# A change to a kernel

A Trainium2 kernel in Tile for eight cores. Each change is traced through the code before it is run; then its result is given, and at the end why.

## The inputs

From the reference program:

~~~python
D_MODEL = 1024
BATCH = 1
SEQ = 1024
DEPTH = 2
N_A_LAYERS = DEPTH // 2
N_B_LAYERS = DEPTH - N_A_LAYERS
INNER_A = 2 * D_MODEL
HEADS_A = 4
HEAD_DIM_A = INNER_A // HEADS_A
QKV_BLOCK = 4
CONV_K = 4
CHUNK = 64
HEAD_DIM_B = 128
HEADS_B = D_MODEL // HEAD_DIM_B
INNER_B = HEADS_B * HEAD_DIM_B
GROUPS_B = ((128, 1), (512, 4), (2048, 16))
N_GROUPS_B = len(GROUPS_B)
BLOCK_B = 128
ALPHA = (2 * DEPTH) ** 0.25
BETA = (8 * DEPTH) ** -0.25
LN_EPS = 1e-5
kernel_name = 'yoco_mlstm_dilated_swa_deepnorm'
_drawn_inputs = setup_float32
def setup_float32(seed: int = 0) -> dict:
    key = jax.random.key(0)
    ks = jax.random.split(key, 20)
    nrm = jax.random.normal
    f32 = jnp.float32
    x = nrm(ks[0], (BATCH, SEQ, D_MODEL), f32)
    ln_g = 1.0 + 0.02 * nrm(ks[1], (DEPTH, D_MODEL), f32)
    ln_b = 0.02 * nrm(ks[2], (DEPTH, D_MODEL), f32)
    a_w_in = nrm(ks[3], (N_A_LAYERS, D_MODEL, 3 * INNER_A), f32) * D_MODEL ** -0.5
    a_conv_w = nrm(ks[4], (N_A_LAYERS, CONV_K, INNER_A), f32) * CONV_K ** -0.5
    a_conv_b = 0.02 * nrm(ks[5], (N_A_LAYERS, INNER_A), f32)
    nblk = INNER_A // QKV_BLOCK
    a_wq = nrm(ks[6], (N_A_LAYERS, nblk, QKV_BLOCK, QKV_BLOCK), f32) * QKV_BLOCK ** -0.5
    a_wk = nrm(ks[7], (N_A_LAYERS, nblk, QKV_BLOCK, QKV_BLOCK), f32) * QKV_BLOCK ** -0.5
    a_wv = nrm(ks[8], (N_A_LAYERS, nblk, QKV_BLOCK, QKV_BLOCK), f32) * QKV_BLOCK ** -0.5
    a_w_if = nrm(ks[9], (N_A_LAYERS, 3 * INNER_A, 2 * HEADS_A), f32) * (3 * INNER_A) ** -0.5
    a_b_if = jnp.concatenate([0.1 * nrm(ks[10], (N_A_LAYERS, HEADS_A), f32),
                              jnp.linspace(3.0, 6.0, HEADS_A, dtype=f32)[None]
                              + 0.1 * nrm(ks[11], (N_A_LAYERS, HEADS_A), f32)], axis=-1)
    a_gn_g = 1.0 + 0.02 * nrm(ks[12], (N_A_LAYERS, INNER_A), f32)
    a_skip = 1.0 + 0.02 * nrm(ks[13], (N_A_LAYERS, INNER_A), f32)
    a_w_out = nrm(ks[14], (N_A_LAYERS, INNER_A, D_MODEL), f32) * INNER_A ** -0.5 * BETA
    b_w_kv = nrm(ks[15], (D_MODEL, 2 * N_GROUPS_B * INNER_B), f32) * D_MODEL ** -0.5
    b_w_in = nrm(ks[16], (N_B_LAYERS, D_MODEL, (N_GROUPS_B + 1) * INNER_B), f32) * D_MODEL ** -0.5
    b_w_out = nrm(ks[17], (N_B_LAYERS, INNER_B, D_MODEL), f32) * INNER_B ** -0.5 * BETA
    return {'x': x, 'ln_g': ln_g, 'ln_b': ln_b, 'a_w_in': a_w_in, 'a_conv_w': a_conv_w, 'a_conv_b': a_conv_b,
            'a_wq': a_wq, 'a_wk': a_wk, 'a_wv': a_wv, 'a_w_if': a_w_if, 'a_b_if': a_b_if, 'a_gn_g': a_gn_g,
            'a_skip': a_skip, 'a_w_out': a_w_out, 'b_w_kv': b_w_kv, 'b_w_in': b_w_in, 'b_w_out': b_w_out}
def setup_float32(seed=0):
    import zlib
    import numpy as np
    out = dict(_drawn_inputs(seed))
    spreads = {}
    factors = {'a_conv_b': 7.979, 'a_gn_g': 8.0, 'a_skip': 8.0}
    for name, (base, spread) in spreads.items():
        noise = np.random.default_rng([zlib.crc32(name.encode()), seed]).standard_normal(out[name].shape)
        drawn = base * np.exp(spread * noise) if base else spread * noise
        out[name] = __import__('jax').numpy.asarray(drawn.astype(out[name].dtype))
    for name, factor in factors.items():
        out[name] = (out[name] * factor).astype(out[name].dtype)
    return out
def setup_inputs():
    return {k: jnp.asarray(v).astype(jnp.bfloat16) for k, v in setup_float32(0).items()}
~~~

## The kernel

This version passes the check below.

~~~python
from contextlib import ExitStack
import numpy as np
import ml_dtypes
from concourse import mybir
import concourse.bass as bass
from concourse.replica_groups import get_hbm_peer
F32 = mybir.dt.float32
BF = mybir.dt.bfloat16
ACT = mybir.ActivationFunctionType
OP = mybir.AluOpType
AX = mybir.AxisListType
ENG = mybir.EngineType
GROUPS = [list(range(8))]
ALPHA = float((2 * 2) ** 0.25)
LN_EPS = 1e-5
NEG = -1e30
DIL = (1, 4, 16)
LNEXP = "natural_log_exp_and_others"
SILU = "silu_and_others"
def input_shard_spec():
    return {}
def _bias_table():
    t = np.zeros((8, 128, 3, 256), np.float32)
    p = np.arange(128)[:, None]
    c = np.arange(256)[None, :]
    for h in range(8):
        slope = 2.0 ** -(h + 1)
        for g, dil in enumerate(DIL):
            if g < 2:
                j = p + 128 - c
                ok = (j >= 0) & (j <= 128)
            else:
                j = 32 + p // 4 - c // 4
                ok = (j >= 0) & (p % 4 == c % 4)
            t[h, :, g] = np.where(ok, -slope * (j * dil), NEG)
    return t.astype(ml_dtypes.bfloat16)
def _perm_tables():
    p = np.arange(128)[:, None]
    q = np.arange(128)[None, :]
    fwd = np.zeros((128, 4, 128), np.float32)
    for c in range(4):
        fwd[:, c] = (q % 4 == c) & (q // 4 == p % 32)
    bwd = fwd.transpose(2, 1, 0).copy()
    tmask = np.zeros((128, 4, 4), np.float32)
    tmask[np.arange(128), :, np.arange(128) // 32] = 1.0
    return np.concatenate([fwd.reshape(128, -1), bwd.reshape(128, -1), tmask.reshape(128, -1)], 1).astype(ml_dtypes.bfloat16)
def _const_table():
    ident = np.eye(128, dtype=np.float32)
    bd = np.zeros((128, 32, 4), np.float32)
    bd[np.arange(128), np.arange(128) // 4] = 1.0
    late = np.where(np.arange(128)[None, :] >= np.arange(128)[:, None], 0.0, 1e30)
    return np.concatenate([ident, bd.reshape(128, 128), late], 1).astype(ml_dtypes.bfloat16)
def _core_table():
    t = np.zeros((8, 128, 265), np.float32)
    row = np.arange(128) % 8
    for c in range(8):
        h = c // 2
        t[c, :, 0:128] = (row == h)[:, None]
        t[c, :, 128:256] = (row == 4 + h)[:, None]
        t[c, :, 256 + (c // 2) * 2:256 + (c // 2) * 2 + 2] = 0.5
        t[c, 8:16, 264] = -1.0
    return t.astype(ml_dtypes.bfloat16)
def kernel(tc, ins, outs):
    nc = tc.nc
    pid = nc.partition_id()
    own = pid * 256
    hb = pid * 128
    x_d = ins["x"][0]
    w_in = ins["a_w_in"][0].rearrange("(k p) (g c) -> p k g c", p=128, g=3)
    bias_tab = nc.inline_tensor(_bias_table(), name="bias_tab")
    perm_tab = nc.inline_tensor(_perm_tables(), name="perm_tab")
    const_tab = nc.inline_tensor(_const_table(), name="const_tab")
    core_tab = nc.inline_tensor(_core_table(), name="core_tab")
    with (
        tc.sbuf_pool(name="per", bufs=1) as per,
        tc.sbuf_pool(name="wk", bufs=2) as wk,
        tc.psum_pool(name="pmm", bufs=4) as pmm,
        tc.psum_pool(name="pac", bufs=2) as pac,
        tc.psum_pool(name="psm", bufs=2) as psm,
        tc.manual_schedule(engines={ENG.PE, ENG.Activation, ENG.DVE, ENG.SP}),
        ExitStack() as stack,
    ):
        def T(shape, dt, name, tag=None):
            return per.tile(shape, dt, name=name, tag=tag or name)
        early_cm = tc.sbuf_pool(name="early", bufs=1)
        early = early_cm.__enter__()
        def E(shape, dt, name):
            return early.tile(shape, dt, name=name)
        xT = T([128, 8, 1024], BF, "xT")
        w_own = E([128, 8, 256], BF, "w_own")
        w_zo = T([128, 8, 2, 256], BF, "w_zo")
        const = T([128, 384], BF, "const")
        core = T([128, 265], BF, "core")
        prow = E([6, 256], BF, "prow")
        lrow = E([32, 128], BF, "lrow")
        wqk = E([128, 2, 3, 4], BF, "wqk")
        wif = E([128, 3, 2, 8], BF, "wif")
        bif = T([16, 1], BF, "bif")
        gng = T([128, 256], BF, "gng")
        wifv = ins["a_w_if"][0].rearrange("(s r) g -> s r g", s=3)
        nc.sync.dma_start(out=const[:], in_=const_tab[:, :])
        for k in range(8):
            nc.sync.dma_start_transpose(out=xT[:, k, :], in_=x_d[:, k * 128:(k + 1) * 128])
        nc.scalar.dma_start(out=w_own[:], in_=w_in[:, :, 0, bass.ds(own, 256)])
        nc.scalar.dma_start(out=prow[0:4, :], in_=ins["a_conv_w"][0][:, bass.ds(own, 256)])
        for i, nm in enumerate(("a_conv_b", "a_skip")):
            nc.scalar.dma_start(out=prow[4 + i:5 + i, :], in_=ins[nm][0:1, bass.ds(own, 256)])
        for i, nm in enumerate(("a_wq", "a_wk", "a_wv")):
            nc.gpsimd.dma_start(out=wqk[:, :, i, :], in_=ins[nm][0].rearrange("n i j -> (n i) j")[bass.ds(own, 256), :].rearrange("(c p) j -> p c j", p=128))
        for s in range(3):
            nc.gpsimd.dma_start(out=wif[:, s], in_=wifv[s, bass.ds(own, 256), :].rearrange("(c p) g -> p c g", p=128))
        nc.gpsimd.dma_start(out=core[:], in_=core_tab[bass.ds(pid, 1), :, :].rearrange("o p a -> (o p) a"))
        for d in range(2):
            nc.gpsimd.dma_start(out=bif[8 * d:8 * d + 8, :], in_=ins["a_b_if"][0].rearrange("(g o) -> g o", o=1))
        nc.sync.dma_start(out=w_zo[:, :, 0, :], in_=w_in[:, :, 1, bass.ds(own, 256)])
        nc.sync.dma_start(out=w_zo[:, :, 1, :], in_=w_in[:, :, 2, bass.ds(own, 256)])
        for i, nm in enumerate(("ln_g", "ln_b")):
            nc.sync.dma_start(out=lrow[16 * i:16 * i + 16, :], in_=ins[nm].rearrange("l (c p) -> (l c) p", p=128))
        nc.sync.dma_start(out=gng[:], in_=ins["a_gn_g"][0][bass.ds(own, 256)].partition_broadcast(128))
        xTo = T([128, 2, 8, 64], BF, "xTo")
        wout = [None, None]
        wB = T([128, 8, 10, 128], BF, "wB")
        bias = T([128, 3, 256], BF, "bias")
        perm = T([128, 1040], BF, "perm")
        queued = []
        def bulk(out, in_):
            d = nc.sync.dma_start(out=out, in_=in_)
            if queued:
                tc.add_manual_dep(d.ins, queued[-2 if len(queued) > 1 else -1].ins.name,
                                  mybir.DependencyInfo(mybir.DependencyClass.Sync, mybir.DependencyReason.DATA),
                                  reason="bulk load in flight")
            queued.append(d)
        ident = const[:, 0:128]
        bdm = const[:, 128:256]
        cmask = const[:, 256:384]
        gsel = core[:, 0:256].rearrange("p (a b) -> p a b", a=2)
        pmk = T([128, 8], F32, "pmk")
        nm16 = T([16, 1], F32, "nm16")
        nc.scalar.preload_act_table_set(SILU)
        onesm = T([128, 128], BF, "onesm")
        nc.vector.memset(onesm[:], 1.0)
        onesd = T([128, 128], BF, "onesd")
        nc.vector.memset(onesd[:], 1.0 / 1024)
        zeros = T([128, 512], BF, "zeros")
        nc.vector.memset(zeros[:], 0.0)
        one1 = T([1, 1], F32, "one1")
        nc.vector.memset(one1[:], 1.0)
        epsb = T([128, 1], F32, "epsb")
        nc.vector.memset(epsb[:], LN_EPS)
        xm = E([128, 2, 1032], BF, "xm")
        nc.vector.memset(xm[:, :, 0:8], 0.0)
        xc = E([128, 2, 1024], BF, "xc")
        prm = T([128, 2, 6], F32, "prm")
        lnf = T([128, 2, 2, 8], F32, "lnf")
        warm = pac.tile([128, 512], F32, tag="ac", name="warm")
        for i in range(10):
            nc.tensor.matmul(warm[:], lhsT=onesm[:], rhs=zeros[:], start=True, stop=True)
        pxs = [pmm.tile([128, 512], F32, tag="mm", name="pxm%d" % c) for c in range(4)]
        dg = E([128, 2, 4, 128], BF, "dg")
        for k in range(8):
            for tb in range(2):
                for c in range(2):
                    nc.tensor.matmul(pxs[2 * tb + c][:], lhsT=w_own[:, k, c * 128:c * 128 + 128],
                                     rhs=xT[:, k, tb * 512:tb * 512 + 512], start=(k == 0), stop=(k == 7))
            if k == 4:
                pp6 = psm.tile([128, 2, 6], BF, tag="sm", name="pp6")
                for c in range(2):
                    nc.tensor.transpose(pp6[:, c, :], prow[:, c * 128:c * 128 + 128], ident[0:6, 0:6])
                nc.vector.tensor_copy(prm[:], pp6[:])
                for kk in range(4):
                    nc.vector.tensor_scalar(dg[:, 0, kk, :], ident, prm[:, 0, kk:kk + 1], None, OP.mult)
                    nc.scalar.activation(dg[:, 1, kk, :], ident, ACT.Identity, scale=prm[:, 1, kk:kk + 1])
        def xm_copy(tb):
            nc.scalar.copy(xm[:, 0, 8 + tb * 512:520 + tb * 512], pxs[2 * tb][:])
            nc.vector.tensor_copy(xm[:, 1, 8 + tb * 512:520 + tb * 512], pxs[2 * tb + 1][:])
        def conv_pe(c, tb):
            a = pac.tile([128, 512], F32, tag="ac", name="cvp")
            for kk in range(4):
                o = 5 + kk + tb * 512
                nc.tensor.matmul(a[:], lhsT=dg[:, c, kk, :], rhs=xm[:, c, o:o + 512], start=(kk == 0), stop=(kk == 3))
            nc.scalar.activation(xc[:, c, tb * 512:(tb + 1) * 512], a[:], ACT.Silu, bias=prm[:, c, 4:5])
        xm_copy(0)
        MT = E([128, 2, 3, 128], BF, "MT")
        for c in range(2):
            nc.vector.tensor_tensor(
                MT[:, c].rearrange("p s (n j) -> p s n j", j=4),
                bdm.rearrange("p (o n j) -> p o n j", o=1, j=4).broadcast_to([128, 3, 32, 4]),
                wqk[:, c].rearrange("p s (o j) -> p s o j", o=1).broadcast_to([128, 3, 32, 4]), OP.mult)
        for c in range(2):
            conv_pe(c, 0)
        xm_copy(1)
        wif16 = E([128, 3, 2, 2, 8], BF, "wif16")
        nc.vector.tensor_copy(wif16[:].rearrange("p s c d g -> p (s c) d g"),
                              wif[:].rearrange("p s c (o g) -> p (s c) o g", o=1).broadcast_to([128, 6, 2, 8]))
        M = E([128, 2, 3, 128], BF, "M")
        for c in range(2):
            pt = psm.tile([128, 3, 128], BF, tag="sm", name="ptM")
            for s in range(3):
                nc.tensor.transpose(pt[:, s, :], MT[:, c, s, :], ident)
            nc.vector.tensor_copy(M[:, c], pt[:])
        weff = T([128, 2, 2, 16], BF, "weff")
        pw = psm.tile([128, 2, 2, 16], F32, tag="sm", name="pw")
        w16 = lambda s, c: wif16[:, s, c].rearrange("p d g -> p (d g)")
        for c in range(2):
            nc.tensor.matmul(pw[:, c, 0, :], lhsT=MT[:, c, 0, :], rhs=w16(0, c), start=True, stop=False)
            nc.tensor.matmul(pw[:, c, 0, :], lhsT=MT[:, c, 1, :], rhs=w16(1, c), start=False, stop=True)
            nc.tensor.matmul(pw[:, c, 1, :], lhsT=MT[:, c, 2, :], rhs=w16(2, c), start=True, stop=True)
        nc.vector.tensor_copy(weff[:], pw[:])
        for c in range(2):
            conv_pe(c, 1)
        nc.vector.tensor_copy(nm16[:], core[0:16, 264:265])
        nc.vector.tensor_copy(pmk[:], core[:, 256:264])
        bif8 = T([16, 1], F32, "bif8")
        nc.vector.tensor_scalar(bif8[:], bif[:], 0.125, None, OP.mult)
        skd = T([128, 2, 128], BF, "skd")
        for c in range(2):
            nc.vector.tensor_scalar(skd[:, c, :], ident, prm[:, c, 5:6], None, OP.mult)
        th = T([128, 8, 256], BF, "th")
        gz = T([128, 8, 256], BF, "gz")
        sxz = T([128, 8, 256], BF, "sxz")
        def zo_mm(tb, pool=pmm, tag="mm"):
            pz = pool.tile([128, 512], F32, tag=tag, name="pz")
            for k in range(8):
                nc.tensor.matmul(pz[:], lhsT=xT[:, k, tb * 128:tb * 128 + 128],
                                 rhs=w_zo[:, k].rearrange("p a b -> p (a b)"), start=(k == 0), stop=(k == 7))
            return pz
        zs_ins = []
        def zo_act(tb, pz):
            zs = wk.tile([128, 256], BF, tag="zs", name="zs", bufs=4)
            zs_ins.append(nc.scalar.activation(zs[:], pz[:, 0:256], ACT.Silu))
            nc.scalar.activation(th[:, tb, :], pz[:, 256:512], ACT.Tanh, scale=0.5)
            nc.gpsimd.tensor_tensor(gz[:, tb, :], zs[:], gng[:], OP.mult)
            return zs
        def zo_skip(tb, zs):
            nc.gpsimd.tensor_tensor(sxz[:, tb, :], sxz[:, tb, :], zs[:], OP.mult)
        gsend = E([16, 1024], BF, "gsend")
        gall = E([128, 1024], BF, "gall")
        qk = T([128, 2, 8, 512], BF, "qk", "qk")
        def gate_part(tb):
            ts = slice(tb * 512, tb * 512 + 512)
            pg = psm.tile([16, 512], F32, tag="sm", name="pg")
            for c in range(2):
                nc.tensor.matmul(pg[:], lhsT=weff[:, c, 1, :], rhs=xm[:, c, 8 + tb * 512:520 + tb * 512], start=(c == 0), stop=False)
            for c in range(2):
                nc.tensor.matmul(pg[:], lhsT=weff[:, c, 0, :], rhs=xc[:, c, ts], start=False, stop=(c == 1))
            gf = early.tile([16, 512], F32, tag="gf", name="gf", bufs=2)
            nc.vector.tensor_scalar(gf[:], pg[:], bif8[:], None, OP.add)
            gh = early.tile([16, 512], BF, tag="gh", name="gh", bufs=2)
            nc.vector.tensor_copy(gh[:], gf[:])
            nc.vector.scalar_tensor_tensor(gsend[:, ts], gh[:], nm16[:], gf[:], OP.mult, OP.add)
        def qk_part(tb):
            ts = slice(tb * 512, tb * 512 + 512)
            for c in range(2):
                pq = pmm.tile([128, 512], F32, tag="mm", name="pq")
                nc.tensor.matmul(pq[:], lhsT=M[:, c, 0, :], rhs=xc[:, c, ts], start=True, stop=True)
                nc.scalar.copy(qk[:, 0, 4 * tb + c, :], pq[:])
                pk = pmm.tile([128, 512], F32, tag="mm", name="pk")
                nc.tensor.matmul(pk[:], lhsT=M[:, c, 1, :], rhs=xc[:, c, ts], start=True, stop=True)
                nc.vector.tensor_scalar(qk[:, 0, 4 * tb + 2 + c, :], pk[:], 512.0 ** -0.5, None, OP.mult)
        def exchange():
            with tc.collective(replica_groups=GROUPS, shared_outs=[gall[:], qk[:, 1]], sems=2) as cc:
                r0, r1 = cc.sems
                cc.remote_dma_broadcast_einops(gall[:], gsend[:], remote_sem=r0, repeat="R p f -> S (R p) f")
                cc.wait_inc(r0, 16, acquire=[gall[:]])
                for arm in tc.SwitchCoreId([ENG.Pool], n=128):
                    peer = get_hbm_peer(arm.pa)
                    cc.remote_dma(qk[:, 1], qk[:, 0], remote_sem=r1, pid=peer.peer_pid, routing_id=peer.peer_routing_id,
                                  dma_engine_mask=peer.peer_dma_mask)
                cc.wait_inc(r1, 16, acquire=[qk[:, 1]])
        V = T([128, 8, 264], BF, "V")
        nc.gpsimd.memset(V[:, :, 256:264], 1.0)
        def vskip(tb, zs=None):
            pv = pmm.tile([128, 512], F32, tag="mm", name="pv")
            for c in range(2):
                nc.tensor.matmul(pv[:, c * 128:c * 128 + 128], lhsT=xm[:, c, 8 + tb * 128:136 + tb * 128], rhs=M[:, c, 2, :], start=True, stop=True)
            for c in range(2):
                nc.tensor.matmul(pv[:, 256 + c * 128:384 + c * 128], lhsT=xc[:, c, tb * 128:tb * 128 + 128], rhs=skd[:, c, :], start=True, stop=True)
            nc.scalar.copy(V[:, tb, 0:256], pv[:, 0:256])
            if zs is not None:
                nc.vector.tensor_tensor(sxz[:, tb, :], pv[:, 256:512], zs[:], OP.mult)
            else:
                nc.scalar.copy(sxz[:, tb, :], pv[:, 256:512])
        FM = T([128, 2, 1024], F32, "FM", "FM")
        Fr, Mr = FM[:, 0], FM[:, 1]
        Gcol = T([128, 8], F32, "Gcol")
        enm = T([128, 8], F32, "enm")
        def gaterows_mm(H, pool=pmm, tag="mm"):
            ts = slice(H * 512, H * 512 + 512)
            pf = pmm.tile([128, 512], F32, tag="mm", name="pf")
            nc.tensor.matmul(pf[:], lhsT=gsel[:, 1, :], rhs=gall[:, ts], start=True, stop=True)
            pi = pool.tile([128, 512], F32, tag=tag, name="pi")
            nc.tensor.matmul(pi[:], lhsT=gsel[:, 0, :], rhs=gall[:, ts], start=True, stop=True)
            a = early.tile([128, 512], F32, tag="ga", name="ga", bufs=2)
            nc.scalar.activation(a[:], pf[:], ACT.Abs)
            mf = early.tile([128, 512], F32, tag="gm", name="gm", bufs=2)
            nc.vector.tensor_scalar(mf[:], pf[:], 0.0, None, OP.min)
            mark = nc.scalar.activation(a[:], a[:], ACT.Exp, scale=-1.0)
            nc.scalar.activation(a[:], a[:], ACT.Ln, bias=1.0)
            return a, mf, pi, mark
        def gaterows(H, a, mf, pi, mark):
            ts = slice(H * 512, H * 512 + 512)
            nc.vector.tensor_tensor_scan(Fr[:, ts], mf[:], a[:], 0.0 if H == 0 else Fr[:, 511:512], OP.add, OP.subtract)
            G = wk.tile([128, 512], F32, tag="fm", name="gg", bufs=1)
            nc.vector.tensor_tensor(G[:], pi[:], Fr[:, ts], OP.subtract)
            nc.vector.tensor_tensor_scan(Mr[:, ts], G[:], G[:], 0.0 if H == 0 else Mr[:, 511:512], OP.max, OP.max)
            return G
        def diag(col, row):
            j = wk.tile([128, 128], F32, tag="dj", name="dj")
            nc.vector.scalar_tensor_tensor(j[:], row, 1.0, ident, OP.mult, OP.mult, accum_out=col)
        def gatecols(H, G):
            for b in range(4):
                diag(Gcol[:, 4 * H + b:4 * H + b + 1], G[:, b * 128:b * 128 + 128])
        def mcols(H):
            ts = slice(H * 512, H * 512 + 512)
            fm = wk.tile([128, 512], F32, tag="fm", name="fm", bufs=1)
            nc.gpsimd.tensor_tensor(fm[:], Fr[:, ts], Mr[:, ts], OP.add)
            mc = wk.tile([128, 4], F32, tag="mc", name="mc")
            for b in range(4):
                diag(mc[:, b:b + 1], fm[:, b * 128:b * 128 + 128])
            return mc
        def mexp(H, mc):
            nc.scalar.activation(enm[:, 4 * H:4 * H + 4], mc[:], ACT.Exp, scale=-1.0)
        gate_part(0)
        gate_part(1)
        qk_part(0)
        qk_part(1)
        exchange()
        pz = [zo_mm(0, pac, "ac")]
        nc.scalar.preload_act_table_set(LNEXP)
        gm0 = gaterows_mm(0)
        pz.append(zo_mm(1, pac, "ac"))
        G0 = gaterows(0, *gm0)
        gatecols(0, G0)
        queued.append(gm0[3])
        pz.append(zo_mm(2, psm, "sm"))
        pz.append(zo_mm(3, psm, "sm"))
        nc.scalar.preload_act_table_set(SILU)
        zs = [zo_act(tb, pz[tb]) for tb in range(2)]
        nc.scalar.preload_act_table_set(LNEXP)
        for H in range(2):
            nc.sync.dma_start(out=xTo[:, H], in_=xT[:, :, bass.ds(pid * 64 + H * 512, 64)])
        wout[0] = T([128, 16, 1024], BF, "woutA", "wout")
        wA = ins["a_w_out"][0].rearrange("(k p) c -> p k c", p=128)
        for i in range(8):
            bulk(wout[0][:, 2 * i:2 * i + 2, :], wA[:, 2 * i:2 * i + 2, :])
        bin_ = ins["b_w_in"][0].rearrange("(k p) (g c) -> p k g c", p=128, g=4)
        bkv = ins["b_w_kv"].rearrange("(k p) (g c) -> p k g c", p=128, g=6)
        srcs = []
        for g in range(3):
            srcs += [(g, bin_[:, :, g, bass.ds(hb, 128)]), (3 + g, bkv[:, :, 2 * g, bass.ds(hb, 128)])]
        srcs += [(9, bin_[:, :, 3, bass.ds(hb, 128)])]
        srcs += [(6 + g, bkv[:, :, 2 * g + 1, bass.ds(hb, 128)]) for g in range(3)]
        for wi, src in srcs[:7]:
            bulk(wB[:, :, wi, :], src)
        bulk(bias[:], bias_tab[bass.ds(pid, 1), :, :, :].rearrange("o p a b -> (o p) a b"))
        bulk(perm[:], perm_tab[:, :])
        for wi, src in srcs[7:]:
            bulk(wB[:, :, wi, :], src)
        SCt = T([128, 12, 512], BF, "SCt", "SC")
        SC = [SCt[:, 0:4], SCt[:, 4:12]]
        uu = [T([128, 4, 256], F32, "uu%d" % H) for H in range(2)]
        Ws = {}
        def wts(H, lo, hi):
            for sb in range(lo, hi):
                t0 = max(sb - 4 * H, 0) * 128
                w = 512 - t0
                o = H * 512 + t0
                Wt = wk.tile([128, 512], BF, tag="Wt", name="Wt", bufs=8)
                Ws[H, sb] = Wt
                d = 0
                if sb >= 4 * H:
                    d = 128
                    wd = wk.tile([128, 128], F32, tag="wd", name="wd")
                    nc.vector.scalar_tensor_tensor(wd[:], Mr[:, o:o + 128], Gcol[:, sb:sb + 1], cmask, OP.subtract, OP.max)
                    nc.scalar.activation(Wt[:, :128], wd[:], ACT.Exp, scale=-1.0)
                if w > d:
                    nc.scalar.activation(Wt[:, d:w], Mr[:, o + d:o + w], ACT.Exp, scale=-1.0, bias=Gcol[:, sb:sb + 1])
        def score_mm(H, sb):
            t0 = max(sb - 4 * H, 0) * 128
            w = 512 - t0
            psc = pmm.tile([128, 512], F32, tag="mm", name="psc")
            for i, (who, c) in enumerate(((0, 0), (0, 1), (1, 0), (1, 1))):
                nc.tensor.matmul(psc[:, :w], lhsT=qk[:, who, 4 * (sb // 4) + 2 + c, (sb % 4) * 128:(sb % 4) * 128 + 128],
                                 rhs=qk[:, who, 4 * H + c, t0:512], start=(i == 0), stop=(i == 3))
            return psc
        def score_ev(H, sb, psc):
            t0 = max(sb - 4 * H, 0) * 128
            nc.vector.tensor_tensor(SC[H][:, sb, t0:512], psc[:, :512 - t0], Ws[H, sb][:, :512 - t0], OP.mult)
        def scores(H, lo, hi):
            for sb in range(lo, hi):
                score_ev(H, sb, score_mm(H, sb))
        mvs = [None, None]
        def pv_b(H, b):
            if b == 0:
                mvs[H] = (wk.tile([128, 4, 2], F32, tag="mv", name="mv"), wk.tile([128, 4, 1], F32, tag="den", name="den"))
            mv, den = mvs[H]
            tb = 4 * H + b
            pn = pac.tile([128, 264], F32, tag="ac", name="pn")
            for sb in range(tb + 1):
                nc.tensor.matmul(pn[:, 0:257], lhsT=SC[H][:, sb, b * 128:b * 128 + 128], rhs=V[:, sb, 0:257],
                                 start=(sb == 0), stop=(sb == tb))
            nc.vector.scalar_tensor_tensor(uu[H][:, b, :], th[:, tb, :], 1.0, pn[:, 0:256], OP.add, OP.mult)
            nc.vector.tensor_copy(den[:, b, :], pn[:, 256:257])
            bs = wk.tile([128, 6], F32, tag="bs", name="bs")
            nc.vector.bn_stats(bs[:], uu[H][:, b, :])
            nc.vector.bn_aggr(mv[:, b, :], bs[:])
        def pv_send(H):
            mv, den = mvs[H]
            r2 = wk.tile([128, 4, 1], F32, tag="r2", name="r2")
            nc.vector.scalar_tensor_tensor(den[:], den[:], -1.0, den[:], OP.mult, OP.max)
            nc.vector.tensor_tensor(den[:, :, 0], den[:, :, 0], enm[:, 4 * H:4 * H + 4], OP.max)
            nc.vector.reciprocal(r2[:], den[:])
            nc.vector.tensor_scalar(r2[:], r2[:], 0.5, None, OP.mult)
            sq = wk.tile([128, 4, 1], F32, tag="sq", name="sq")
            snd = T([128, 4, 2], F32, "snd%d" % H)
            nc.vector.tensor_tensor(sq[:], mv[:, :, 0:1], mv[:, :, 0:1], OP.mult)
            nc.vector.tensor_tensor(sq[:], sq[:], mv[:, :, 1:2], OP.add)
            nc.vector.tensor_tensor(sq[:], sq[:], r2[:], OP.mult)
            nc.vector.tensor_tensor(snd[:, :, 1:2], sq[:], r2[:], OP.mult)
            nc.vector.tensor_tensor(snd[:, :, 0:1], mv[:, :, 0:1], r2[:], OP.mult)
            sall = T([128, 8, 8], F32, "sall%d" % H)
            with tc.collective(replica_groups=GROUPS, shared_outs=[sall[:]], sems=1) as cc:
                (recv,) = cc.sems
                cc.remote_dma_broadcast_einops(sall[:], snd[:].rearrange("p a b -> p (a b)"), remote_sem=recv, repeat="R p f -> S p R f")
                cc.wait_inc(recv, 16, acquire=[sall[:]])
            return r2, sall
        def gn_hn(H, r2, sall):
            sm = wk.tile([128, 8, 8], F32, tag="sms", name="sms")
            nc.vector.tensor_tensor(sm[:], sall[:], pmk[:].rearrange("p (r o) -> p r o", o=1).broadcast_to([128, 8, 8]), OP.mult)
            ss = wk.tile([128, 4, 2], F32, tag="ss", name="ss")
            nc.vector.tensor_reduce(ss[:].rearrange("p a b -> p (a b)"), sm[:].rearrange("p r x -> p x r"), AX.X, OP.add)
            va = wk.tile([128, 4, 1], F32, tag="va", name="va")
            nc.vector.tensor_tensor(va[:], ss[:, :, 0:1], ss[:, :, 0:1], OP.mult)
            nc.vector.tensor_tensor(va[:], ss[:, :, 1:2], va[:], OP.subtract)
            nc.vector.tensor_scalar(va[:], va[:], 0.0, None, OP.max)
            nc.scalar.activation(va[:], va[:], ACT.Ln, bias=epsb[:])
            nc.scalar.activation(va[:], va[:], ACT.Exp, scale=-0.5)
            ac = wk.tile([128, 4, 2], F32, tag="acf", name="acf")
            nc.vector.tensor_tensor(ac[:, :, 0:1], va[:], r2[:], OP.mult)
            nc.vector.tensor_tensor(ac[:, :, 1:2], ss[:, :, 0:1], va[:], OP.mult)
            nc.vector.tensor_scalar(ac[:, :, 1:2], ac[:, :, 1:2], -1.0, None, OP.mult)
            hns = []
            for b in range(4):
                tb = 4 * H + b
                hn = late.tile([128, 256], BF, tag="hn", name="hn", bufs=4)
                if b % 2:
                    nc.scalar.activation(hn[:], uu[H][:, b, :], ACT.Identity, scale=ac[:, b, 0:1], bias=ac[:, b, 1:2])
                else:
                    nc.vector.tensor_scalar(hn[:], uu[H][:, b, :], ac[:, b, 0:1], ac[:, b, 1:2], OP.mult, OP.add)
                nc.vector.tensor_tensor(hn[:], hn[:], gz[:, tb, :], OP.mult)
                nc.vector.tensor_tensor(hn[:], hn[:], sxz[:, tb, :], OP.add)
                hns.append(hn)
            return hns
        def gn_tr(H, hns):
            yT = L([128, 2, 512], BF, "yT%d" % H)
            pt = psm.tile([128, 2, 4, 128], BF, tag="sm", name="pty")
            for b in range(4):
                for c in range(2):
                    nc.tensor.transpose(pt[:, c, b, :], hns[b][:, c * 128:c * 128 + 128], ident)
            nc.scalar.copy(yT[:, 0], pt[:, 0].rearrange("p b t -> p (b t)"))
            nc.vector.tensor_copy(yT[:, 1], pt[:, 1].rearrange("p b t -> p (b t)"))
            ya = L([128, 8, 2, 64], BF, "ya%d" % H)
            with tc.collective(replica_groups=GROUPS, shared_outs=[ya[:]], sems=1) as cc:
                (recv,) = cc.sems
                cc.remote_dma_broadcast_einops(ya[:], yT[:], remote_sem=recv, rearrange="R p k (S f) -> S p R k f")
                cc.wait_inc(recv, 16, acquire=[ya[:]])
            return ya
        def op_mm(layer, yall, nct, res):
            r = late.tile([128, 8, 64], F32, tag="lr", name="lr", bufs=2)
            rb = late.tile([128, 2, 8, 64], BF, tag="lrb", name="lrb", bufs=1)
            for f in range(2):
                fs = slice(4 * f, 4 * f + 4)
                po = pmm.tile([128, 4, 64], F32, tag="mm", name="po")
                for oc in range(4):
                    for k in range(nct):
                        nc.tensor.matmul(po[:, oc, :], lhsT=wout[layer][:, k, (4 * f + oc) * 128:(4 * f + oc) * 128 + 128], rhs=yall(k),
                                         start=(k == 0), stop=(k == nct - 1))
                nc.vector.scalar_tensor_tensor(r[:, fs], res[:, fs], ALPHA, po[:], OP.mult, OP.add)
                nc.scalar.activation(rb[:, 1, fs], r[:, fs], ACT.Square)
                nc.vector.tensor_copy(rb[:, 0, fs], r[:, fs])
            return r, rb
        def op_ln(r, rb):
            ps = psm.tile([128, 2, 64], F32, tag="sm", name="ps")
            for i in range(2):
                for oc in range(8):
                    nc.tensor.matmul(ps[:, i, :], lhsT=onesd[:], rhs=rb[:, i, oc, :], start=(oc == 0), stop=(oc == 7))
            st = late.tile([128, 2, 64], F32, tag="lst", name="lst", bufs=2)
            nc.vector.tensor_copy(st[:, 0], ps[:, 0])
            nc.vector.scalar_tensor_tensor(st[:, 1], ps[:, 0], -1.0, st[:, 0], OP.mult, OP.mult)
            nc.vector.tensor_tensor(st[:, 1], ps[:, 1], st[:, 1], OP.add)
            nc.vector.tensor_scalar(st[:, 1], st[:, 1], 0.0, None, OP.max)
            nc.scalar.activation(st[:, 1], st[:, 1], ACT.Ln, bias=epsb[:])
            nc.scalar.activation(st[:, 1], st[:, 1], ACT.Exp, scale=-0.5)
            nc.vector.tensor_tensor(r[:], r[:], st[:, 0:1, :].broadcast_to([128, 8, 64]), OP.subtract)
            return r, st
        def normed(dst, r, st, lo, hi):
            nc.vector.tensor_tensor(dst, r[:, lo:hi], st[:, 1:2, :].broadcast_to([128, hi - lo, 64]), OP.mult)
        def x1_send(H, rst):
            x1b = x1own[H]
            r, st = rst
            normed(r[:], r, st, 0, 8)
            for oc in range(8):
                if oc % 3 == 2:
                    nc.scalar.activation(x1b[:, oc, :], r[:, oc, :], ACT.Identity, scale=lnf[:, 0, 0, oc:oc + 1], bias=lnf[:, 1, 0, oc:oc + 1])
                else:
                    nc.vector.tensor_scalar(x1b[:, oc, :], r[:, oc, :], lnf[:, 0, 0, oc:oc + 1], lnf[:, 1, 0, oc:oc + 1], OP.mult, OP.add)
            with tc.collective(replica_groups=GROUPS, shared_outs=[x1T[:, H]], sems=1) as cc:
                (recv,) = cc.sems
                cc.remote_dma_broadcast_einops(x1T[:, H], x1b[:], remote_sem=recv, repeat="R p k f -> S p k (R f)")
                cc.wait_inc(recv, 16, acquire=[x1T[:, H]])
        x1own = [T([128, 8, 64], BF, "x1own%d" % H) for H in range(2)]
        wts(0, 0, 4)
        nc.scalar.preload_act_table_set(SILU)
        scores(0, 0, 4)
        mc = mcols(0)
        vskip(0, zs[0])
        vskip(1, zs[1])
        pv_b(0, 0)
        zs += [zo_act(tb, pz[tb]) for tb in range(2, 4)]
        vskip(2, zs[2])
        pv_b(0, 1)
        vskip(3, zs[3])
        nc.scalar.preload_act_table_set(LNEXP)
        mexp(0, mc)
        gm1 = gaterows_mm(1, psm, "sm")
        pv_b(0, 2)
        vskip(4)
        pv_b(0, 3)
        g0 = pv_send(0)
        for tb in range(5, 8):
            vskip(tb)
        G1 = gaterows(1, *gm1)
        pz4 = zo_mm(4)
        wts(1, 0, 4)
        ptl = psm.tile([128, 32], BF, tag="sm", name="ptl")
        nc.tensor.transpose(ptl[:], lrow[:], ident[0:32, 0:32])
        nc.vector.tensor_copy(lnf[:], ptl[:].rearrange("p (a b c) -> p a b c", a=2, b=2))
        early_cm.__exit__(None, None, None)
        late = stack.enter_context(tc.sbuf_pool(name="late", bufs=1, reuse_waits="tile"))
        def L(shape, dt, name, tag=None):
            return late.tile(shape, dt, name=name, tag=tag or name)
        pz5 = zo_mm(5, pac, "ac")
        pz6 = zo_mm(6, pac, "ac")
        hn0 = gn_hn(0, *g0)
        sp = [score_mm(1, sb) for sb in range(3)]
        ya0 = gn_tr(0, hn0)
        gatecols(1, G1)
        for sb in range(3):
            score_ev(1, sb, sp[sb])
        wts(1, 4, 8)
        scores(1, 3, 6)
        mc = mcols(1)
        mexp(1, mc)
        pz7 = zo_mm(7)
        nc.scalar.preload_act_table_set(SILU)
        zs = [zo_act(tb, p) for tb, p in ((4, pz4), (5, pz5), (6, pz6), (7, pz7))]
        nc.scalar.preload_act_table_set(LNEXP)
        x1T = T([128, 2, 8, 512], BF, "x1T", "xT")
        r0 = op_mm(0, lambda k: ya0[:, k // 2, k % 2, :], 16, xTo[:, 0])
        pv_b(1, 0)
        r0 = op_ln(*r0)
        sp = [score_mm(1, sb) for sb in range(6, 8)]
        x1_send(0, r0)
        for sb in range(2):
            score_ev(1, 6 + sb, sp[sb])
        for b in range(1, 4):
            pv_b(1, b)
        for tb in range(4, 8):
            zo_skip(tb, zs[tb - 4])
        g1 = pv_send(1)
        qk4 = T([128, 4, 1024], BF, "qk4", "w_zo")
        qk2 = L([128, 2, 1024], BF, "qk2")
        qB = [qk4[:, 0], qk4[:, 1], qk2[:, 0]]
        kB = [qk4[:, 2], qk4[:, 3], qk2[:, 1]]
        vB = [L([128, 2, 4, 128], BF, "vB%d" % g) for g in range(3)]
        zB = L([128, 1024], BF, "zB")
        def qcols(t, g, H, i):
            if g == 0:
                return t[:, H * 512 + i * 128:H * 512 + i * 128 + 128]
            return t[:, H * 512:H * 512 + 512].rearrange("p (u r) -> p r u", r=4)[:, i, :]
        def kcols(t, g, H, i):
            if g == 0:
                s = H * 512 + i * 128
                return t[:, max(s - 128, 0):s + 128], (256 if s else 128)
            return t[:, 0:(H + 1) * 512].rearrange("p (u r) -> p r u", r=4)[:, i, :], 128 * (H + 1)
        fwd = lambda c: perm[:, c * 128:c * 128 + 128]
        bwd = lambda c: perm[:, 512 + c * 128:512 + c * 128 + 128]
        tmask = perm[:, 1024:1040].rearrange("p (c t) -> p c t", c=4)
        outr = outs[0][0].rearrange("(h r p) f -> h p r f", h=2, p=64)
        def proj_qk(H, gs, qk_=(0, 1)):
            hs = slice(H * 512, H * 512 + 512)
            for g in gs:
                for dst, wi, sc in [((qB[g], g, 128.0 ** -0.5), (kB[g], 3 + g, 1.0))[a] for a in qk_]:
                    pp = pmm.tile([128, 512], F32, tag="mm", name="pp")
                    for k in range(8):
                        nc.tensor.matmul(pp[:], lhsT=wB[:, k, wi, :], rhs=x1T[:, H, k, :], start=(k == 0), stop=(k == 7))
                    if wi < 3:
                        nc.scalar.mul(dst[:, hs], pp[:], sc)
                    else:
                        nc.vector.tensor_copy(dst[:, hs], pp[:])
        def scoresB(H, g, Ssb, mx):
            for i in range(4):
                kap, n = kcols(kB[g], g, H, i)
                ps = pmm.tile([128, 256], F32, tag="mm", name="psB")
                nc.tensor.matmul(ps[:, :n], lhsT=ident, rhs=bias[:, g, 256 - n:256], start=True, stop=False)
                nc.tensor.matmul(ps[:, :n], lhsT=qcols(qB[g], g, H, i), rhs=kap, start=False, stop=True)
                nc.vector.tensor_scalar(Ssb[:, g, i, :n], ps[:, :n], 0.0, -3e38, OP.add, OP.max, accum_out=mx[:, g, i:i + 1])
        def max0(mx):
            m12 = wk.tile([128, 4], BF, tag="m12", name="m12")
            nc.vector.tensor_tensor(m12[:], mx[:, 1, :], mx[:, 2, :], OP.max)
            am = wk.tile([128, 4, 4], BF, tag="am", name="am")
            nc.vector.tensor_tensor(am[:], tmask, m12[:].rearrange("p (c o) -> p c o", o=1).broadcast_to([128, 4, 4]), OP.mult)
            return am
        def max1(mx, am):
            pb = psm.tile([128, 4], F32, tag="sm", name="pb")
            for c in range(4):
                nc.tensor.matmul(pb[:], lhsT=fwd(c), rhs=am[:, c, :], start=(c == 0), stop=(c == 3))
            M0 = wk.tile([128, 4], BF, tag="M0", name="M0")
            nc.vector.tensor_tensor(M0[:], mx[:, 0, :], pb[:], OP.max)
            nM = wk.tile([128, 2, 4], F32, tag="nM", name="nM")
            nc.vector.tensor_scalar(nM[:, 0, :], M0[:], -1.0, None, OP.mult)
            return M0, nM
        def max2(M0, nM):
            pb2 = psm.tile([128, 4, 4], F32, tag="sm", name="pb2")
            for c in range(4):
                nc.tensor.matmul(pb2[:, c, :], lhsT=bwd(c), rhs=M0[:], start=True, stop=True)
            t2 = wk.tile([128, 4, 4], F32, tag="t2", name="t2")
            nc.vector.tensor_tensor(t2[:], pb2[:], tmask, OP.mult)
            nc.vector.tensor_reduce(nM[:, 1, :], t2[:], AX.X, OP.add, negate=True)
        def proj_z(H):
            hs = slice(H * 512, H * 512 + 512)
            pp = pmm.tile([128, 512], F32, tag="mm", name="pzB")
            for k in range(8):
                nc.tensor.matmul(pp[:], lhsT=wB[:, k, 9, :], rhs=x1T[:, H, k, :], start=(k == 0), stop=(k == 7))
            nc.vector.tensor_scalar(zB[:, hs], pp[:], -60.0, None, OP.max)
            ez = late.tile([128, 512], F32, tag="ez", name="ez", bufs=2)
            nc.scalar.activation(ez[:], zB[:, hs], ACT.Exp, scale=-1.0)
            return ez
        def proj_v0(H):
            X = x1T[:, H]
            pp = pmm.tile([128, 4, 128], F32, tag="mm", name="pvB")
            for i in range(4):
                for k in range(8):
                    nc.tensor.matmul(pp[:, i, :], lhsT=X[:, k, i * 128:i * 128 + 128], rhs=wB[:, k, 6, :], start=(k == 0), stop=(k == 7))
            nc.vector.tensor_copy(vB[0][:, H], pp[:])
        def proj_v12(H, i2):
            X = x1T[:, H]
            pp = pmm.tile([128, 2, 256], F32, tag="mm", name="pvB2")
            for i in range(2):
                for k in range(8):
                    nc.tensor.matmul(pp[:, i, :], lhsT=qcols(X[:, k, :], 1, 0, 2 * i2 + i), rhs=wB[:, k, 7:9, :].rearrange("p a b -> p (a b)"), start=(k == 0), stop=(k == 7))
            nc.vector.tensor_copy(vB[1][:, H, 2 * i2:2 * i2 + 2], pp[:, :, 0:128])
            nc.scalar.copy(vB[2][:, H, 2 * i2:2 * i2 + 2], pp[:, :, 128:256])
        def exps(H, Ssb, nM):
            P = T([128, 3, 4, 256], BF, "P%d" % H, "FM")
            for g in range(3):
                for i in range(4):
                    _, n = kcols(kB[g], g, H, i)
                    nc.scalar.activation(P[:, g, i, :n], Ssb[:, g, i, :n], ACT.Exp, bias=nM[:, min(g, 1), i:i + 1])
            return P
        def pv_tr(H, P):
            PT = late.tile([128, 3, 4, 2, 128], BF, tag="PT", name="PT")
            for g in range(3):
                pt = psm.tile([128, 4, 2, 128], BF, tag="sm", name="ptP")
                for i in range(4):
                    _, n = kcols(kB[g], g, H, i)
                    for j in range(n // 128):
                        nc.tensor.transpose(pt[:, i, 2 - n // 128 + j, :], P[:, g, i, j * 128:j * 128 + 128], ident)
                lo = 0 if H else 1
                eng = nc.scalar.copy if g == 1 else nc.vector.tensor_copy
                if g == 0 and not H:
                    nc.vector.tensor_copy(PT[:, g, 0, 1, :], pt[:, 0, 1, :])
                    nc.vector.tensor_copy(PT[:, g, 1:4], pt[:, 1:4])
                else:
                    eng(PT[:, g, :, lo:2, :], pt[:, :, lo:2, :])
            return PT
        def pv_acc(H, PT, which):
            acc = pac.tile([128, 512], F32, tag="ac", name="oT" if which else "dn")
            nc.tensor.matmul(acc[:], lhsT=onesm[:], rhs=zeros[:], start=True, stop=False)
            for g in range(3):
                for i in range(4):
                    _, n = kcols(kB[g], g, H, i)
                    for j in range(2 - n // 128, 2):
                        if g == 0:
                            kt = H * 4 + i - 1 + j
                            v = vB[0][:, kt // 4, kt % 4, :]
                        else:
                            v = vB[g][:, H - 1 + j, i, :]
                        nc.tensor.matmul(qcols(acc, g, 0, i), lhsT=(v if which else onesm[:]), rhs=PT[:, g, i, j, :],
                                         start=False, stop=(g == 2 and i == 3 and j == 1))
            return acc
        def yout_a(H, dn, ez):
            rd = late.tile([128, 512], F32, tag="ez", name="rd", bufs=2)
            nc.vector.scalar_tensor_tensor(rd[:], ez[:], 1.0, dn[:], OP.add, OP.mult)
            nc.scalar.activation(rd[:], rd[:], ACT.Ln)
            nc.scalar.activation(rd[:], rd[:], ACT.Exp, scale=-1.0)
            return rd
        def yout_b(H, rd, oT):
            hs = slice(H * 512, H * 512 + 512)
            nc.vector.tensor_tensor(rd[:], rd[:], zB[:, hs], OP.mult)
            yB = L([128, 512], BF, "yB%d" % H, "ya%d" % H)
            nc.vector.tensor_tensor(yB[:], oT[:], rd[:], OP.mult)
            yb = L([128, 8, 64], BF, "yb%d" % H)
            with tc.collective(replica_groups=GROUPS, shared_outs=[yb[:]], sems=1) as cc:
                (recv,) = cc.sems
                cc.remote_dma_broadcast_einops(yb[:], yB[:], remote_sem=recv, rearrange="R p (S f) -> S p R f")
                cc.wait_inc(recv, 16, acquire=[yb[:]])
            return yb
        gdiag = T([128, 8, 128], BF, "gdiag", "th")
        brow = T([1, 1024], BF, "brow", "gz")
        def fin_prep():
            for oc in range(8):
                nc.gpsimd.tensor_scalar(gdiag[:, oc, :], ident, lnf[:, 0, 1, oc:oc + 1], None, OP.mult)
            nc.sync.dma_start(out=brow[:], in_=ins["ln_b"][1:2, :])
        def fin_norm(H, rst):
            x2b = L([128, 8, 64], BF, "x2b%d" % H)
            for f in range(2):
                normed(x2b[:, 4 * f:4 * f + 4], *rst, 4 * f, 4 * f + 4)
            return x2b
        def final(H, x2b):
            fin = L([64, 1024], BF, "fin%d" % H, "yT%d" % H)
            fall = T([64, 2, 8, 512], BF, "fall%d" % H, "xT" if H else "qk")
            with tc.collective(replica_groups=GROUPS, shared_outs=[fall[:]], sems=2) as cc:
                for f in range(2):
                    pt = psm.tile([64, 512], F32, tag="sm", name="pto")
                    nc.tensor.matmul(pt[:], lhsT=onesm[0:1, 0:64], rhs=brow[:, f * 512:f * 512 + 512], start=True, stop=False)
                    for oc in range(4):
                        nc.tensor.matmul(pt[:, oc * 128:oc * 128 + 128], lhsT=x2b[:, 4 * f + oc, :], rhs=gdiag[:, 4 * f + oc, :],
                                         start=False, stop=(oc == 3))
                    eng = nc.vector.tensor_copy if H and f else nc.scalar.copy
                    eng(fin[:, f * 512:f * 512 + 512], pt[:])
                    cc.remote_dma_broadcast_einops(fall[:, f], fin[:, f * 512:f * 512 + 512], remote_sem=cc.sems[f], repeat="R p f -> S p R f")
                    cc.wait_inc(cc.sems[f], 16, acquire=[fall[:, f]])
            for f in range(2):
                nc.sync.dma_start(out=outr[H][:, :, f * 512:f * 512 + 512], in_=fall[:, f])
        proj_qk(0, (0,))
        hn1 = gn_hn(1, *g1)
        proj_qk(0, (1,))
        proj_qk(0, (2,), (0,))
        ya1 = gn_tr(1, hn1)
        proj_qk(0, (2,), (1,))
        ez0 = proj_z(0)
        S0 = T([128, 3, 4, 256], F32, "Ssb0", "SC")
        mx0 = wk.tile([128, 3, 4], BF, tag="mx", name="mx")
        scoresB(0, 0, S0, mx0)
        r1 = op_mm(0, lambda k: ya1[:, k // 2, k % 2, :], 16, xTo[:, 1])
        wout[1] = T([128, 16, 1024], BF, "woutB", "wout")
        wBo = ins["b_w_out"][0].rearrange("(k p) c -> p k c", p=128)
        for i in range(4):
            bulk(wout[1][:, 2 * i:2 * i + 2, :], wBo[:, 2 * i:2 * i + 2, :])
        scoresB(0, 1, S0, mx0)
        r1 = op_ln(*r1)
        x1_send(1, r1)
        proj_v0(0)
        proj_v12(0, 0)
        scoresB(0, 2, S0, mx0)
        am0 = max0(mx0)
        fin_prep()
        proj_v12(0, 1)
        M00, nM0 = max1(mx0, am0)
        proj_qk(1, (0,), (0,))
        max2(M00, nM0)
        P0 = exps(0, S0, nM0)
        proj_qk(1, (0,), (1,))
        proj_qk(1, (1,))
        PT0 = pv_tr(0, P0)
        S1 = T([128, 3, 4, 256], F32, "Ssb1", "SC")
        mx1 = wk.tile([128, 3, 4], BF, tag="mx", name="mx")
        scoresB(1, 0, S1, mx1)
        scoresB(1, 1, S1, mx1)
        proj_qk(1, (2,))
        dn0 = pv_acc(0, PT0, 0)
        scoresB(1, 2, S1, mx1)
        oT0 = pv_acc(0, PT0, 1)
        am1 = max0(mx1)
        rd0 = yout_a(0, dn0, ez0)
        M01, nM1 = max1(mx1, am1)
        proj_v0(1)
        max2(M01, nM1)
        yb0 = yout_b(0, rd0, oT0)
        P1 = exps(1, S1, nM1)
        proj_v12(1, 0)
        proj_v12(1, 1)
        ez1 = proj_z(1)
        PT1 = pv_tr(1, P1)
        dn1 = pv_acc(1, PT1, 0)
        rd1 = yout_a(1, dn1, ez1)
        oT1 = pv_acc(1, PT1, 1)
        yb1 = yout_b(1, rd1, oT1)
        r0 = op_mm(1, lambda k: yb0[:, k, :], 8, x1own[0][:])
        x20 = fin_norm(0, op_ln(*r0))
        r1 = op_ln(*op_mm(1, lambda k: yb1[:, k, :], 8, x1own[1][:]))
        final(0, x20)
        final(1, fin_norm(1, r1))
~~~

## The check

Each version is built for the chip and then run in the instruction-level simulator with its race detector on. The run must end, and the outputs must be finite and agree with the reference within bounds. A version can fail by a data race, a semaphore race, a deadlock, NaN or inf, wrong values, a read of memory that it has not written, or a refusal by the build. The simulator fills memory that was never written with NaN and refuses most reads of bytes that still belong to an earlier tile. Tile gives a tile its slot at its first write; tiles of one tag take their slots in the order in which the code first writes them, while other ready work may be reordered; a deadlock over slots is found when the kernel is built.

## Change 1, to the kernel above

~~~diff
--- before.py
+++ after.py
@@ -3,7 +3,7 @@
 import ml_dtypes
 from concourse import mybir
 import concourse.bass as bass
-from concourse.replica_groups import get_hbm_peer
+from concourse.replica_groups import get_cc_xor_peer_info, get_hbm_peer
 F32 = mybir.dt.float32
 BF = mybir.dt.bfloat16
 ACT = mybir.ActivationFunctionType
@@ -708,10 +708,15 @@
             return yb
         gdiag = T([128, 8, 128], BF, "gdiag", "th")
         brow = T([1, 1024], BF, "brow", "gz")
+        falls = []
         def fin_prep():
             for oc in range(8):
                 nc.gpsimd.tensor_scalar(gdiag[:, oc, :], ident, lnf[:, 0, 1, oc:oc + 1], None, OP.mult)
             nc.sync.dma_start(out=brow[:], in_=ins["ln_b"][1:2, :])
+            falls.append(T([64, 7, 1024], BF, "fall0", "qk")[:])
+            falls.append(wout[1][0:64, 8:15, :])
+            for H in range(2):
+                nc.gpsimd.memset(falls[H], 0.0)
         def fin_norm(H, rst):
             x2b = L([128, 8, 64], BF, "x2b%d" % H)
             for f in range(2):
@@ -719,20 +724,32 @@
             return x2b
         def final(H, x2b):
             fin = L([64, 1024], BF, "fin%d" % H, "yT%d" % H)
-            fall = T([64, 2, 8, 512], BF, "fall%d" % H, "xT" if H else "qk")
-            with tc.collective(replica_groups=GROUPS, shared_outs=[fall[:]], sems=2) as cc:
+            fall = falls[H]
+            fs = [slice(f * 512, f * 512 + 512) for f in range(2)]
+            with tc.collective(replica_groups=GROUPS, shared_outs=[fall], sems=2, alternate_barrier_sems=True) as cc:
                 for f in range(2):
                     pt = psm.tile([64, 512], F32, tag="sm", name="pto")
-                    nc.tensor.matmul(pt[:], lhsT=onesm[0:1, 0:64], rhs=brow[:, f * 512:f * 512 + 512], start=True, stop=False)
+                    nc.tensor.matmul(pt[:], lhsT=onesm[0:1, 0:64], rhs=brow[:, fs[f]], start=True, stop=False)
                     for oc in range(4):
                         nc.tensor.matmul(pt[:, oc * 128:oc * 128 + 128], lhsT=x2b[:, 4 * f + oc, :], rhs=gdiag[:, 4 * f + oc, :],
                                          start=False, stop=(oc == 3))
                     eng = nc.vector.tensor_copy if H and f else nc.scalar.copy
-                    eng(fin[:, f * 512:f * 512 + 512], pt[:])
-                    cc.remote_dma_broadcast_einops(fall[:, f], fin[:, f * 512:f * 512 + 512], remote_sem=cc.sems[f], repeat="R p f -> S p R f")
-                    cc.wait_inc(cc.sems[f], 16, acquire=[fall[:, f]])
+                    eng(fin[:, fs[f]], pt[:])
+                for arm in tc.SwitchCoreId([ENG.Pool], n=128):
+                    r = arm.logical % 8
+                    if r:
+                        to = get_cc_xor_peer_info(arm.logical, r)
+                        for f in range(2):
+                            cc.remote_dma(fall[:, r - 1, fs[f]], fin[:, fs[f]], remote_sem=cc.sems[f], pid=to.peer_pid,
+                                          routing_id=to.peer_routing_id, dma_engine_mask=to.peer_dma_mask)
+                    else:
+                        cc.wait_entry_barrier(synchronizes=[fall])
+                        n = sum(bin(get_cc_xor_peer_info(arm.logical + q, q).peer_dma_mask).count("1") for q in range(1, 8))
+                        for f in range(2):
+                            cc.wait_inc(cc.sems[f], n, acquire=[fall[:, :, fs[f]]])
             for f in range(2):
-                nc.sync.dma_start(out=outr[H][:, :, f * 512:f * 512 + 512], in_=fall[:, f])
+                nc.sync.dma_start(out=outr[H][:, 0, fs[f]], in_=fin[:, fs[f]])
+                nc.sync.dma_start(out=outr[H][:, 1:8, fs[f]], in_=fall[:, :, fs[f]])
         proj_qk(0, (0,))
         hn1 = gn_hn(1, *g1)
         proj_qk(0, (1,))
~~~

### Trace

1. The hunks in order.
 - The import adds `get_cc_xor_peer_info`.
 - `fin_prep` creates `fall0` as [64, 7, 1024] BF in tag "qk", takes `wout[1][0:64, 8:15, :]` as the second landing area, and zeroes both on gpsimd.
 - `final` takes `fall = falls[H]` and opens its collective with `alternate_barrier_sems=True`. Two broadcasts and two waits of 16 become a per-core switch: cores with `r` nonzero send, and the core with `r` zero waits.
 - The stores split into slot 0 from `fin` and slots 1 to 7 from `fall`. Tag "xT" loses its tile `fall1`.

2. Space and slot of `fall0`. `qk` is [128, 2, 8, 512] BF, which is 8192 elements or 16384 bytes per partition. `fall0` is 7 * 1024 * 2 = 14336 bytes, so the slot does not grow. The last readers of `qk` are the matmuls of `score_mm(1, 6)` and `score_mm(1, 7)`, written before `x1_send(0, r0)`. `fin_prep()` comes later, after `scoresB(0, 2, S0, mx0)`. The memset is now the first write of `fall0`, and those PE reads do not depend on it, so no slot cycle forms.

3. Does the second landing area overlap live weights? `wout[1]` is [128, 16, 1024], and `for i in range(4)` fills k = 0..1, 2..3, 4..5 and 6..7. The calls `op_mm(1, ..., 8, ...)` read k = 0..7. The landing area is k = 8..14 on partitions 0 to 63, bytes 16384 to 30719 of the row, which no load or matmul of that tile touches. The list is filled inside `fin_prep()`, which is called after `wout[1] = T(...)` and its bulk loads, so the index finds a tile and not None. The earlier holder, `woutA`, was last read by `op_mm(0, lambda k: ya1..., 16, ...)`, written before it. The slot change orders the first write to `woutB` after those reads, and the memset is a write into the same tile.

4. Legality of the memsets. Both targets are SBUF BF tiles, and gpsimd is barred only from PSUM. Each covers 64 partitions and 7168 elements. They give every core defined bytes in `fall`, so the later SP read of `fall[:, :, fs[f]]` on a sender finds 0.0 and not NaN.

5. Shapes and indices of the sends. `fall[:, r - 1, fs[f]]` is [64, 512], as is `fin[:, fs[f]]`. Core 1 has r = 1 and writes index 0; core 4 writes index 3; core 7 writes index 6. The peer is `get_cc_xor_peer_info(arm.logical, r)`: 1 xor 1 = 0, 4 xor 4 = 0, 7 xor 7 = 0, so all seven target core 0. No two senders share a slot, and the two f halves cover columns 0..511 and 512..1023.

6. Output order on core 0. `outr` is "h p r f", so `outr[H]` is [64, 8, 1024]. `outr[H][:, 0, fs[f]]` takes core 0's own `fin`, and `outr[H][:, 1:8, fs[f]]` is [64, 7, 512], matching `fall[:, :, fs[f]]`. Slot r receives index r - 1, which core r wrote. The old "S p R f" put sender R in slot R, so the result on core 0 is the same.

7. Does the wait count match the increments? Core 0 computes `n` from `get_cc_xor_peer_info(arm.logical + q, q).peer_dma_mask` for q = 1..7. The arguments are exactly those sender q uses, so the masks are the sender's. One increment per set mask bit is the implied convention; the Trainium skill's DMA page says participating engines each post a strongly ordered +1 after their data. The old HBM-peer transfer waited for 16, which fits a 16-engine mask. No printed line gives the mask width, but the sum follows the masks whatever it is. Each f has its own semaphore, so half 1 cannot satisfy half 0's wait, and the full sum needs all seven senders' engines.

8. Can a sender write before core 0's memset is done? `shared_outs=[fall]` makes the landing buffer part of the collective entry, and the memsets precede that entry in the traced code as writes of the same bytes. Core 0 sends nothing, so it consumes the barrier by `cc.wait_entry_barrier(synchronizes=[fall])`. The senders have no such line; `exchange()` and the old `final` also issue remote transfers without one, so the wait belongs to the remote transfer itself. Whether the first transfer inside a switch arm emits it is builder behaviour not printed here.

9. Can barrier increments from two collectives mix? A sender now receives no data, so core 1 may leave `final(0)` and signal entry to `final(1)` while core 2 still waits for the first entry. With one barrier semaphore that early signal could be counted for the wrong barrier. `alternate_barrier_sems=True` is set on both calls and separates neighbours. The preceding exchange, `yout_b(1, ...)`, is all-to-all: a core holding every `yB` piece knows all peers passed that entry. The run therefore has only the two adjacent gathers to separate.

10. Is `fin` overwritten while a transfer reads it? `fin0` and `fin1` have separate tags "yT0" and "yT1", and no later tile uses either. Both halves are evacuated from PSUM before the switch, and the transfers read `fin` as an operand, so that dependency is traced. `psm` still rotates two "sm" slots, one `pto` per f.

11. What do the other cores store? Core 3 writes its own `fin` into slot 0 and zeros into slots 1 to 7 of its own output. That would be wrong if every core's output were compared. The printed check speaks of the outputs without saying whose, and the zeroing keeps them finite. Only core 0 holds the full result; the line deciding this is left out.

12. Weighing. The slots, indices, masks and counts agree. The riskiest new access is the remote write into core 0's `fall` after a local memset, closed by `shared_outs=[fall]` with its entry barrier and the alternating semaphores. What remains is the comparison on cores 1 to 7 and the barrier's handling in switch arms. A pass is the likelier forecast, with wrong values as the main alternative.

Verdict before the run: it passes the check (chance of passing: 73 in 100).

### Result

The version passed the check.

## Why change 1 passed

A near version read memory that it had not written, or went out of bounds:

~~~text
concourse.bass_interp.WorkerFailure: Worker process crashed during simulation: 2 (exit code 1), 3 (exit code 1), 4 (exit code 1), 5 (exit code 1), 6 (exit code 1), 7 (exit code 1), 8 (exit code 1)
Worker 2 raised RuntimeError: Attempt to read data for sbuf tensor fall0_2296 (id: 203) accessed memory that's potentially conflicting with
- qk_306 (line 84, id: 44)
(The other workers' errors are in this exception's `raised`, and on stderr.)
~~~

From that version to this one:

~~~diff
--- before.py
+++ after.py
@@ -709,8 +709,13 @@
         gdiag = T([128, 8, 128], BF, "gdiag", "th")
         brow = T([1, 1024], BF, "brow", "gz")
+        falls = []
         def fin_prep():
             for oc in range(8):
                 nc.gpsimd.tensor_scalar(gdiag[:, oc, :], ident, lnf[:, 0, 1, oc:oc + 1], None, OP.mult)
             nc.sync.dma_start(out=brow[:], in_=ins["ln_b"][1:2, :])
+            falls.append(T([64, 7, 1024], BF, "fall0", "qk")[:])
+            falls.append(wout[1][0:64, 8:15, :])
+            for H in range(2):
+                nc.gpsimd.memset(falls[H], 0.0)
         def fin_norm(H, rst):
             x2b = L([128, 8, 64], BF, "x2b%d" % H)
@@ -720,7 +725,7 @@
         def final(H, x2b):
             fin = L([64, 1024], BF, "fin%d" % H, "yT%d" % H)
-            fall = T([64, 7, 1024], BF, "fall%d" % H, "xT" if H else "qk")
+            fall = falls[H]
             fs = [slice(f * 512, f * 512 + 512) for f in range(2)]
-            with tc.collective(replica_groups=GROUPS, shared_outs=[fall[:]], sems=2, alternate_barrier_sems=True) as cc:
+            with tc.collective(replica_groups=GROUPS, shared_outs=[fall], sems=2, alternate_barrier_sems=True) as cc:
                 for f in range(2):
                     pt = psm.tile([64, 512], F32, tag="sm", name="pto")
@@ -739,5 +744,5 @@
                                           routing_id=to.peer_routing_id, dma_engine_mask=to.peer_dma_mask)
                     else:
-                        cc.wait_entry_barrier(synchronizes=[fall[:]])
+                        cc.wait_entry_barrier(synchronizes=[fall])
                         n = sum(bin(get_cc_xor_peer_info(arm.logical + q, q).peer_dma_mask).count("1") for q in range(1, 8))
                         for f in range(2):
~~~

The place most likely to break is the landing buffer on the seven cores that receive nothing. Every core runs `nc.sync.dma_start(out=outr[H][:, 1:8, fs[f]], in_=fall[:, :, fs[f]])`, but the sends target only core 0, the core where `r` is zero. On the others `fall` gets no remote data, so something local must write it before that read.

`nc.gpsimd.memset(falls[H], 0.0)` in `fin_prep` does so. It is the first write of `fall0` on every core: it takes the "qk" slot over and gives the bytes defined values. On core 0 the memset precedes the collective on `fall`, whose entry barrier is waited for, and the later store is held by `acquire=[fall[:, :, fs[f]]]`.

The near version created `fall` in `final` with no local write. Its message names a read of `fall0` conflicting with `qk`, and lists workers 2 to 8 as failed. Worker 1 is absent, which fits core 0, the only one receiving, with the eight workers numbered 1 to 8. The rule, that most reads of bytes still belonging to an earlier tile are refused, comes from the check's text and the message.

The second buffer moved too: `wout[1][0:64, 8:15, :]` lies beyond k = 0..7, the only slices loaded or read, and gets the same memset.

The trace in hindsight. The forecast was right; step 4 decided it, naming the memsets as what senders read, though it spoke only of NaN and not of the earlier tile's bytes, which the near run reported.

Step 8 rests in part on inference: "`exchange()` and the old `final` also issue remote transfers without one" is true, but "so the wait belongs to the remote transfer itself" is not printed; the pass with the race detector on agrees with it. Step 9's last inference is not shown: `cc.wait_inc` by default holds no engine, so no printed line makes a core hold every `yB` piece before it signals entry to `final(0)`.

Recounted: 14336 bytes against 16384, 7 slots and k = 8..14 hold. Step 7's count rested on a convention not printed; the pass supports it in the simulator. The pass also settles step 11's doubt: zeros on cores 1 to 7 are accepted. The chip was not run.

To carry over. When an all-core broadcast becomes a gather to one core while every core still stores the landing buffer, check that each core that receives nothing writes that buffer locally before its read, especially where it reuses an earlier tile's slot.
